# A change to a kernel

A Trainium2 kernel in Tile for eight cores. Each change is traced through the code before it is run; then its result is given, and at the end why.

## The inputs

From the reference program:

~~~python
D_MODEL = 1024
BATCH = 1
SEQ = 128
DEPTH = 2
DEC_BATCH = 1
DEC_SEQ = 1024
PAST_LEN = 256
GRID_W = 64
N_MIXERS = 2
N_GLA_LAYERS = (DEPTH + N_MIXERS - 1) // N_MIXERS
N_FNET_LAYERS = DEPTH // N_MIXERS
GLA_HEADS = 4
GLA_QK = D_MODEL // 2
GLA_V = D_MODEL
GLA_DK = GLA_QK // GLA_HEADS
GLA_DV = GLA_V // GLA_HEADS
GATE_RANK = 16
GATE_TAU = 16.0
CHUNK = 64
GLA_IN = 2 * GLA_QK + 2 * GLA_V + 2 * GATE_RANK
FNET_GROUPS = 4
FNET_GW = D_MODEL // FNET_GROUPS
FFN_DIM = 2816
CONV_W = 3
EPS = 1e-6
kernel_name = "hybrid_gla_fnet_diffusion_step"
_drawn_inputs = setup_float32
def setup_float32(seed: int = 0) -> dict:
    key = jax.random.key(0)
    ks = jax.random.split(key, 24)
    f32 = jnp.float32
    nrm = lambda k, shape, s: jax.random.normal(k, shape, f32) * s
    D = D_MODEL
    return {
        'x_prompt': nrm(ks[0], (BATCH, SEQ, D), 1.0),
        'x_sample': nrm(ks[1], (DEC_BATCH, DEC_SEQ, D), 1.0),
        'state_gla': nrm(ks[2], (DEC_BATCH, N_GLA_LAYERS, 2, GLA_HEADS, GLA_DK, GLA_DV), 0.5),
        'c': nrm(ks[3], (DEC_BATCH, D), 1.0),
        'c_ctx': nrm(ks[4], (D,), 1.0),
        'norm_mix_g': 1.0 + nrm(ks[5], (DEPTH, D), 0.02),
        'norm_ffn_g': 1.0 + nrm(ks[6], (DEPTH, D), 0.02),
        'w_mod': nrm(ks[7], (DEPTH, D, 6 * D), 0.5 * D ** -0.5),
        'b_mod': nrm(ks[8], (DEPTH, 6 * D), 0.02),
        'gla_w_in': nrm(ks[9], (N_GLA_LAYERS, D, GLA_IN), D ** -0.5),
        'gla_w_g2': nrm(ks[10], (N_GLA_LAYERS, 2, GATE_RANK, GLA_QK), GATE_RANK ** -0.5),
        'gla_b_g': nrm(ks[11], (N_GLA_LAYERS, 2, GLA_QK), 0.1),
        'gla_norm_g': 1.0 + nrm(ks[12], (N_GLA_LAYERS, GLA_DV), 0.02),
        'gla_w_o': nrm(ks[13], (N_GLA_LAYERS, GLA_V, D), GLA_V ** -0.5),
        'fnet_w_in': nrm(ks[14], (N_FNET_LAYERS, D, D), D ** -0.5),
        'fnet_w_o': nrm(ks[15], (N_FNET_LAYERS, D, D), D ** -0.5),
        'ffn_w_up': nrm(ks[16], (DEPTH, D, 2 * FFN_DIM), D ** -0.5),
        'ffn_conv_w': nrm(ks[17], (DEPTH, CONV_W, FFN_DIM), CONV_W ** -0.5),
        'ffn_conv_b': nrm(ks[18], (DEPTH, FFN_DIM), 0.02),
        'ffn_w_down': nrm(ks[19], (DEPTH, FFN_DIM, D), FFN_DIM ** -0.5),
        'final_norm_g': 1.0 + nrm(ks[20], (D,), 0.02),
    }
def setup_float32(seed=0):
    import zlib
    import numpy as np
    out = dict(_drawn_inputs(seed))
    spreads = {}
    factors = {'state_gla': 8.0,
     'norm_ffn_g': 7.225,
     'gla_norm_g': 8.0,
     'ffn_conv_b': 8.0,
     'final_norm_g': 2.946}
    for name, (base, spread) in spreads.items():
        noise = np.random.default_rng([zlib.crc32(name.encode()), seed]).standard_normal(out[name].shape)
        drawn = base * np.exp(spread * noise) if base else spread * noise
        out[name] = __import__('jax').numpy.asarray(drawn.astype(out[name].dtype))
    for name, factor in factors.items():
        out[name] = (out[name] * factor).astype(out[name].dtype)
    return out
def setup_inputs():
    return {k: jnp.asarray(v).astype(jnp.bfloat16) for k, v in setup_float32(0).items()}
~~~

## The kernel

This version passes the check below. Parts that the changes do not touch are left out, as marked.

~~~python
import numpy as np
import ml_dtypes
from concourse import bass, mybir
BF = mybir.dt.bfloat16
F32 = mybir.dt.float32
OP = mybir.AluOpType
AF = mybir.ActivationFunctionType
AX = mybir.AxisListType
ALL = [list(range(8))]
C8 = ("core_a", "core_b", "hbm")
T = 144
FB = [(0, 128), (128, 128), (256, 96)]
def input_shard_spec():
    return {
        "x_prompt": (None, C8, None),
        "x_sample": (None, C8, None),
        "state_gla": (None, None, None, ("core_a", "core_b"), None, "hbm"),
        "c": (None, C8),
        "c_ctx": (C8,),
        "w_mod": (None, C8, None),
        "ffn_conv_w": (None, None, C8),
        "ffn_conv_b": (None, C8),
        "ffn_w_down": (None, C8, None),
    }
def _tables():
    p = np.arange(128)
    ident = np.eye(128)
# ... lines 28 to 31 left out
    sb = ((p[:, None] >= np.arange(16)[None, :]) & (p[:, None] < 16)).astype(np.float64)
# ... lines 33 to 41 left out
    small = np.concatenate([ident, ones, mf, mb, sf, sb, ccp, scp, cx, sx], axis=1)
# ... lines 43 to 45 left out
    for par in range(2):
        a2 = 2 * np.pi * ((t[:, None] * (2 * m + par)[None, :]) % 1024) / 1024
        for cs, fn in enumerate((np.cos, np.sin)):
            big[:, :, par, cs, :] = (fn(a2) / 32).reshape(4, 128, 512).transpose(1, 0, 2)
    return small.astype(ml_dtypes.bfloat16), big.reshape(128, 8192).astype(ml_dtypes.bfloat16)
def kernel(tc, ins, outs):
    nc = tc.nc
    V, S, P, G = nc.vector, nc.scalar, nc.tensor, nc.gpsimd
# ... lines 54 to 59 left out
    with tc.sbuf_pool(name="sb", bufs=1) as sp, tc.psum_pool(name="ps", bufs=8) as pp, \
            tc.manual_schedule(engines={ET.PE, ET.Activation, ET.DVE, ET.SP}):
        def sb(shape, dt=BF, name=None, tag=None, bufs=1):
            return sp.tile(shape, dt, name=name, tag=tag or name, bufs=bufs)
        def ps(dt=F32):
            return pp.tile([128, 512 if dt == F32 else 1024], dt, name="ps", tag="ps")
        def ld(out, in_, eng=None, after=None):
            i = (eng or nc.sync).dma_start(out=out, in_=in_)
# ... lines 68 to 73 stand in the diff
                inc = cc.remote_dma_broadcast_einops(dst, src, remote_sem=recv, **{kind: pat})
                cc.wait_inc(recv, inc, acquire=[dst])
        def a2a(dst, src):
            coll(dst, src, "R p S f -> S p R f", "rearrange")
        def ag(dst, src):
            coll(dst, src, "R p f -> S p R f", "repeat")
        def TT(o, a, b, op):
            return V.tensor_tensor(o, a, b, op)
        NLE = "natural_log_exp_and_others"
# ... lines 83 to 93 stand in the diff
        wr = sb([128, 8, 1024], BF, "wr")
        wo = sb([128, 8, 1024], BF, "wo")
        w2 = sb([33, 1024], BF, "w2", tag="A")
        s0 = sb([128, 2, 128], BF, "s0")
# ... lines 98 to 105 stand in the diff
        ld(craw[:, 1:2], ins["c_ctx"][:].rearrange("(p a) -> p a", a=1), nc.scalar)
        ld(wm0[:, 0:2048], ins["w_mod"][0, :, 0:2048])
        ld(xl[:], ins["x_sample"][0])
        ld(cst[:, 0:544], small_d[:, 0:544])
        ld(xc[:], ins["x_prompt"][0], nc.scalar)
        S.preload_act_table_set(SIL)
        ld(vrows[0:96, :], ins["b_mod"][:, :].rearrange("l (b q) -> (l b) q", q=128), nc.scalar)
        ld(vrows[96:112, :], ins["norm_mix_g"][:, :].rearrange("l (b q) -> (l b) q", q=128))
        ld(vrows[112:128, :], ins["norm_ffn_g"][:, :].rearrange("l (b q) -> (l b) q", q=128))
        ld(w2[0:16, 0:512], ins["gla_w_g2"][0, 0])
        ld(w2[16:32, 512:1024], ins["gla_w_g2"][0, 1])
        ld(w2[32:33, :], ins["gla_b_g"][0:1].rearrange("a z k -> a (z k)"))
        ld(wqk[:, :, 1024:1056], wiv[:, :, 3072:3104])
        ident = cst[:, 0:128]
# ... lines 120 to 124 left out
        cxT = cst[:, 1568:1696]
        sxT = cst[:, 1696:1824]
        sc = sb([128, 2], BF, "sc")
        S.activation(sc[:], craw[:], AF.Silu)
        S.preload_act_table_set(NLE)
        MOD = sb([128, 96, 2], F32, "MOD")
# ... lines 131 to 137 stand in the diff
                P.matmul(p[:, (b - b0) * 2:(b - b0) * 2 + 2], w[:, (b % 48) * 128 - cs:(b % 48) * 128 + 128 - cs], sc[:], start=True, stop=True)
            return V.tensor_copy(mp[:, b0:b1, :].rearrange("p a b -> p (a b)"), p[:, 0:(b1 - b0) * 2])
        def mods_ag(b0, b1):
            n = (b1 - b0) * 2
            ag(mall[:, :, 0:n], mp[:, b0:b1, :].rearrange("p a b -> p (a b)"))
        def mods_sum(b0, b1):
            n = (b1 - b0) * 2
            mv = MOD[:, b0:b1, :].rearrange("p a b -> p (a b)")
            V.tensor_reduce(mv, mall[:, :, 0:n].rearrange("p r f -> p f r"), AX.X, OP.add)
# ... lines 147 to 176 stand in the diff
                P.matmul(p[:, 0:w], ones, sqv[:, k, :], start=(k == 0), stop=(k == 7))
            S.activation(out, p[:, 0:w], AF.Ln, bias=epst[:], scale=1.0 / n)
            S.activation(out, out, AF.Exp, scale=-0.5)
        def gain(l, j, goff):
            g = sb([128, 8, 2], F32, f"G{l}{j}")
            b0 = l * 48 + (j + 1) * 8
# ... lines 183 to 198 stand in the diff
                for i in range(group):
                    for k in range(8):
                        P.matmul(p[:, i * wd:(i + 1) * wd], w[:, k, c0 + (b + i) * 128:c0 + (b + i + 1) * 128], rhs(k), start=(k == 0), stop=(k == 7))
                evict(b, p)
        p = ps()
        for k in range(8):
            P.matmul(p[0:32, 0:T], wqk[:, k, 1024:1056], hT[:, k, :], start=(k == 0), stop=(k == 7))
        glr = sb([33, T], BF, "glr")
        V.memset(glr[32:33, :], 1.0)
        V.tensor_copy(glr[0:32, :], p[0:32, 0:T])
        gm = sb([128, 8 * T], F32, "gm", tag="xg")
        gl_ = sb([128, 8 * T], F32, "gl_", tag="yrA")
        PP = sb([128, 2, 4 * T + 1], F32, "PP", tag="u")
        V.memset(PP[:, 0, 0:1], 0.0)
        V.memset(PP[:, 1, 0:1], 0.0)
        for z in range(2):
            for i0 in (0, 2):
                p = ps()
                for i in range(2):
                    s = z * 4 + i0 + i
                    P.matmul(p[:, i * T:(i + 1) * T], w2[:, s * 128:(s + 1) * 128], glr[:], start=True, stop=True)
                c0, c1 = (z * 4 + i0) * T, (z * 4 + i0 + 2) * T
                S.activation(gl_[:, c0:c1], p[:, 0:2 * T], AF.Abs)
                V.tensor_scalar(gm[:, c0:c1], p[:, 0:2 * T], 0.0, None, OP.min)
# ... lines 223 to 239 stand in the diff
        D1, D2, Dd, Dl = DD1[:, 0], DD1[:, 1], DD2[:, 0], DD2[:, 1]
        Dc1 = sb([128, 8, 16], F32, "Dc1")
        Dc2 = sb([128, 8, 16], F32, "Dc2")
        dec = sb([128, 8, 2], F32, "dec")
        EAB = sb([128, 4, 8, 128], BF, "EAB", tag="yrB")
        E1, E2, Ep, Em = EAB[:, 0], EAB[:, 1], EAB[:, 2], EAB[:, 3]
# ... lines 246 to 248 left out
        QS = sb([128, 8, 128], BF, "QS", tag="act", bufs=3)
# ... lines 250 to 253 left out
        r16 = 1.0 / 16
        PSz = [PP[:, z, 0:576].rearrange("p (s t) -> p s t", t=T) for z in range(2)]
        PIz = [PP[:, z, 1:577].rearrange("p (s t) -> p s t", t=T) for z in range(2)]
        bc = lambda ap, n: ap.to_broadcast([128, 4, n])
        zsl = [slice(0, 4), slice(4, 8)]
# ... lines 259 to 264 stand in the diff
            V.tensor_tensor_scan(PP[:, z, 1:577], gm[:, zc], gl_[:, zc], 0.0, OP.add, OP.subtract)
            if z == 0:
                TT(D2[:, zs, :], X[:, :, 0:128], bc(PI_[:, :, 127:128], 128), OP.subtract)
# ... lines 268 to 278 stand in the diff
        M_(KS[:, 0:4, :], kl, E2[:, 0:4, :])
        M_(KSC[:, 0:4, :], kc, Ec2[:, 0:4, :])
        M_(KS[:, 4:8, :], kl, E1[:, 4:8, :])
# ... lines 282 to 345 stand in the diff
        S.activation(El[:, :, 64:128], Dl[:, :, 64:128], AF.Exp, scale=r16)
        S.activation(E1[:, 0:4, :], D1[:, 0:4, :], AF.Exp, scale=r16)
# ... lines 348 to 357 stand in the diff
        M_(KD[:, z0, :], kl, Em[:, z0, :])
        M_(KD[:, z1, :], kl, Ep[:, z1, :])
        M_(XL[:, z0, 0:64], kl[:, :, 0:64], El[:, z0, 0:64])
        M_(XL[:, z0, 64:128], ql[:, :, 64:128], El[:, z0, 64:128])
        M_(XL[:, z1, 0:64], ql[:, :, 0:64], El[:, z1, 0:64])
# ... lines 363 to 372 left out
        for z in range(2):
            p = ps()
            p1 = ps()
            for h in range(4):
                s = 4 * z + h
                P.matmul(p[:, h * 128:(h + 1) * 128], KD[:, s, :], QD[:, s, :], start=True, stop=True)
            for h in range(4):
                s = 4 * z + h
                P.matmul(p1[:, h * 64:(h + 1) * 64], XL[:, s, :], XL[:, s, 64:128] if z == 0 else XL[:, s, 0:64], start=True, stop=True)
            TT(A[:, 4 * z:4 * z + 4, :], p[:].rearrange("p (h t) -> p h t", h=4), mask[z].unsqueeze(1).to_broadcast([128, 4, 128]), OP.mult)
            pv = p1[:, 0:256].rearrange("p (h t) -> p h t", h=4)
            if z == 0:
                S.copy(A[0:64, 0:4, 64:128], pv[0:64])
            else:
                S.copy(A[64:128, 4:8, 0:64], pv[64:128])
        p = ps()
        for s in range(8):
# ... lines 390 to 429 stand in the diff
        S.copy(SsC[:, :, 0:128], Sh[2][:, 0:8, :])
        S.copy(SsC[:, :, 128:256], Sh[3][:, 1:9, :])
# ... lines 432 to 441 stand in the diff
        xg2 = sb([128, 8, T], F32, "xg2", tag="xg")
        HALF = ((0, 64), (64, 80))
        def o_half(hf):
            c0, w = HALF[hf]
            banks = []
            for b0 in ((0,) if hf == 0 else (0, 4)):
                nb = 8 if hf == 0 else 4
                p = ps()
                for bi in range(nb):
# ... lines 451 to 453 left out
                    for z in range(2):
                        P.matmul(p[:, lo:lo + 64], vt[:, blk * 128:(blk + 1) * 128], A[:, 4 * z + h, c0:c0 + 64], start=(z == 0), stop=False)
                    for z in range(2):
                        P.matmul(p[:, lo:lo + 64], SaL[:, blk, z * 128:(z + 1) * 128], QS[:, 4 * z + h, c0:c0 + 64], start=False, stop=(z == 1))
                    if hf == 1:
                        for z in range(2):
                            P.matmul(p[:, lo + 64:lo + 80], vct[:, blk * 128:(blk + 1) * 128], Ac[:, 4 * z + h, :], start=(z == 0), stop=False)
                        for z in range(2):
                            P.matmul(p[:, lo + 64:lo + 80], SaC[:, blk, z * 128:(z + 1) * 128], QC[:, 4 * z + h, :], start=False, stop=(z == 1))
                pv = p[:, 0:nb * w].rearrange("p (b t) -> p b t", b=nb)
                S.activation(osq[:, b0:b0 + nb, c0:c0 + w], pv, AF.Square)
                banks.append((b0, nb, pv))
            p = ps()
            orstd = sb([128, 4, 80], F32, "orstd")
            for h in range(4):
                for a in range(2):
                    P.matmul(p[:, h * w:(h + 1) * w], ones, osq[:, 2 * h + a, c0:c0 + w], start=(a == 0), stop=(a == 1))
            rv = orstd[:, :, 0:w]
            S.activation(rv, p[:, 0:4 * w].rearrange("p (h t) -> p h t", h=4), AF.Ln, bias=epst[:], scale=1.0 / 256)
            S.activation(rv, rv, AF.Exp, scale=-0.5)
            ot = sb([128, 8, 80], F32, "ot", tag="tmp")
            for b0, nb, pv in banks:
                for a in range(2):
                    TT(ot[:, b0 + a:b0 + nb:2, 0:w], pv[:, a:nb:2, :], orstd[:, b0 // 2:(b0 + nb) // 2, 0:w], OP.mult)
            TT(og[:, :, c0:c0 + w], ot[:, :, 0:w], RS[:, :, c0:c0 + w], OP.mult)
        def gadd(hf, d0, nd, pv, l, j):
# ... lines 480 to 482 left out
            TT(tmp[:, 0:nd, 0:64], pv[:, :, 0:64], gt[:, :, 0:1].to_broadcast([128, nd, 64]), OP.mult)
            if hf == 1:
                TT(tmp[:, 0:nd, 64:80], pv[:, :, 64:80], gt[:, :, 1:2].to_broadcast([128, nd, 16]), OP.mult)
            xv = xT[:, d0:d0 + nd, c0:c0 + w]
            TT(xv, tmp[:, 0:nd, 0:w], xv, OP.add)
            S.activation(sq[:, d0:d0 + nd, c0:c0 + w], xv, AF.Square)
        def proj_half(hf, w_, src, evict):
            c0, w = HALF[hf]
            for d0 in ((0,) if hf == 0 else (0, 4)):
                nd = 8 if hf == 0 else 4
                p = ps()
                for i in range(nd):
                    for k in range(8):
                        P.matmul(p[:, i * w:(i + 1) * w], w_[:, k, (d0 + i) * 128:(d0 + i + 1) * 128], src[:, k, c0:c0 + w] if src.shape[2] == T else src[:, k, :], start=(k == 0), stop=(k == 7))
                evict(d0, nd, p[:, 0:nd * w].rearrange("p (d t) -> p d t", d=nd))
        def scaled(hf, out, g, op=OP.mult):
            pass
        def norm_half(hf, gb, dst):
            c0, w = HALF[hf]
            g, bb = gb
            xgv = xg2[:, :, c0:c0 + w]
            TT(xgv[:, :, 0:64], xT[:, :, c0:c0 + 64], g[:, :, 0:1].to_broadcast([128, 8, 64]), OP.mult)
            if hf == 1:
                TT(xgv[:, :, 64:80], xT[:, :, 128:144], g[:, :, 1:2].to_broadcast([128, 8, 16]), OP.mult)
            rs = sb([128, T], F32, "rstd", bufs=2)
            rstd_of(sq[:, :, c0:c0 + w], w, rs[:, 0:w])
            TT(xgv, xgv, rs[:, 0:w].unsqueeze(1).to_broadcast([128, 8, w]), OP.mult)
            TT(dst[:, :, 0:64], xgv[:, :, 0:64], bb[:, :, 0:1].to_broadcast([128, 8, 64]), OP.add)
            if hf == 1:
                TT(dst[:, :, 64:80], xgv[:, :, 64:80], bb[:, :, 1:2].to_broadcast([128, 8, 16]), OP.add)
        hbuf = {}
        def hhalf(hf):
            return sb([128, 8, HALF[hf][1]], BF, f"h{'AB'[hf]}", tag=("vct", "hB")[hf])
        def ffn_in(hf, l, gb):
# ... lines 517 to 520 left out
            ag(H[:], f2(hh[:]))
            return H[:].rearrange("p r (k t) -> p r k t", k=8)
        o_half(0)
        proj_half(0, wo, og, lambda d0, nd, pv: gadd(0, d0, nd, pv, 0, 2))
        o_half(1)
        gb = {}
        def load_up(l):
            wu = sb([128, 8, 2, 352], BF, f"wu{l}", tag="wu")
            src = ins["ffn_w_up"][l].rearrange("(k p) n -> p k n", p=128)
            ld(wu[:, :, 0, :], src[:, :, bass.ds(pid * 352, 352)])
            ld(wu[:, :, 1, :], src[:, :, bass.ds(pid * 352 + 2816, 352)])
            return wu
        def load_down(l):
            wd = sb([128, 3, 1024], BF, f"wd{l}", tag="wd")
# ... lines 535 to 545 stand in the diff
        HB0 = ffn_in(1, 0, gb0)
# ... lines 547 to 556 stand in the diff
                    for k in range(8):
                        lw = wu[:, k, w, o:o + n]
                        if hf == 0:
                            P.matmul(bk[0][0:n, :], lw, H[:, :, k, :], start=(k == 0), stop=(k == 7))
                        else:
# ... lines 562 to 567 stand in the diff
                for i, pa in enumerate(pr[0]):
                    nr = 8 if hf == 0 else 4
                    src = pa[0:n, 0:nr * wt].rearrange("p (r t) -> p r t", t=wt)[:, :, 0:64]
                    dst = act[0:n, i * 4:i * 4 + nr, :]
                    S.activation(dst, src, AF.Identity, bias=cbv, scale=cwv(1))
                    V.scalar_tensor_tensor(dst[:, :, 1:64], src[:, :, 0:63], cwv(0), dst[:, :, 1:64], OP.mult, OP.add)
                    V.scalar_tensor_tensor(dst[:, :, 0:63], src[:, :, 1:64], cwv(2), dst[:, :, 0:63], OP.mult, OP.add)
                if hf == 1:
                    cb = sb([128, 130], F32, "cb")
                    actc = sb([128, 128], F32, "actc", tag="Dc1")
                    V.memset(cb[:, 0:130:129], 0.0)
                    for i, pa in enumerate(pr[0]):
                        S.copy(cb[0:n, 1 + 64 * i:65 + 64 * i].rearrange("p (r t) -> p r t", t=16), pa[0:n, 0:320].rearrange("p (r t) -> p r t", t=80)[:, :, 64:80])
                    S.activation(actc[0:n], cb[0:n, 1:129], AF.Identity, bias=cbv, scale=cwv(1))
                    V.scalar_tensor_tensor(actc[0:n], cb[0:n, 0:128], cwv(0), actc[0:n], OP.mult, OP.add)
                    V.scalar_tensor_tensor(actc[0:n], cb[0:n, 2:130], cwv(2), actc[0:n], OP.mult, OP.add)
# ... lines 584 to 586 left out
                for i, pg in enumerate(pr[1]):
                    nr = 8 if hf == 0 else 4
                    TT(u[0:n, b, i * 4:i * 4 + nr, :], sa[0:n, i * 4:i * 4 + nr, 0:wt], pg[0:n, 0:nr * wt].rearrange("p (r t) -> p r t", t=wt), OP.mult)
        def down_d(hf, wd, u, d, ys, dd, ei):
            wt = HALF[hf][1]
            for i in ((0,) if hf == 0 else (0, 1)):
                nr = 8 if hf == 0 else 4
                p = ps()
                for b, (o, n) in enumerate(FB):
                    P.matmul(p[:, 0:nr * wt], wd[0:n, b, d * 128:(d + 1) * 128], u[0:n, b, 4 * i:4 * i + nr, :].rearrange("p r t -> p (r t)"), start=(b == 0), stop=(b == 2))
                e = (S.copy if (ei + i) % 2 else V.tensor_copy)
                e(ys[:, 4 * i:4 * i + nr, dd * wt:(dd + 1) * wt], p[:, 0:nr * wt].rearrange("p (r t) -> p r t", t=wt))
        def sum_piece(hf, yr, d0, l):
            wt = HALF[hf][1]
            p = ps()
            for r in range(8):
                P.matmul(p[:, 0:4 * wt], ident, yr[:, r, :], start=(r == 0), stop=(r == 7))
            gadd(hf, d0, 4, p[:, 0:4 * wt].rearrange("p (d t) -> p d t", d=4), l, 5)
        def ffn(l, wu, wd, HA, HB, mid_up, mid_down, next_half):
# ... lines 606 to 608 left out
            up_half(0, l, wu, HA, uA)
            mid_up()
            up_half(1, l, wu, HB, uB)
            mid_down()
            Y = []
            for hf in range(2):
# ... lines 615 to 618 left out
                Y.append((YS, YR))
            (YSA, YRA), (YSB, YRB) = Y
            for d in range(8):
                down_d(0, wd, uA, d, YSA[:, d // 4], d % 4, d)
                if d % 4 == 3:
                    a2a(YRA[:, d // 4], YSA[:, d // 4])
            S.preload_act_table_set(NLE)
            for d in range(8):
                down_d(1, wd, uB, d, YSB[:, d // 4], d % 4, d)
                if d % 4 == 3:
                    a2a(YRB[:, d // 4], YSB[:, d // 4])
# ... lines 630 to 635 left out
                sum_piece(1, YRB[:, i], 4 * i, l)
            next_half(1)
        fw = sb([128, 8, 1024], BF, "fw", tag="wqk")
        fo = sb([128, 8, 1024], BF, "fo", tag="wo")
        tab = sb([128, 4, 2, 2, 512], BF, "tab", tag="wv")
# ... lines 641 to 650 stand in the diff
            ag(fall[:], fin[:])
            for z in range(2):
                for h in range(4):
                    ld(outs[2][0, 0, z, h].rearrange("k (a d) -> k a d", a=2), fall[:, 2 * h:2 * h + 2, z * 128:(z + 1) * 128])
# ... lines 655 to 663 stand in the diff
        us = {}
        ur = sb([128, 8, T], BF, "ur", tag="og")
        def fnet_in(hf):
            hh = hhalf(hf)
            norm_half(hf, st["gb"], hh)
            c0, w = HALF[hf]
            u_ = sb([128, 8, w], BF, f"us{hf}", tag=("h", "orstd")[hf])
            proj_half(hf, fw, hh, lambda d0, nd, pv: S.copy(u_[:, d0:d0 + nd, :], pv))
            a2a(ur[:, :, c0:c0 + w], u_[:])
        ffn(0, wu0, wd0, HA0, HB0, mid_up0, mid_down0, fnet_in)
        wd1 = load_down(1)
        wu1 = st["wu"]
        uc = sb([128, 128], BF, "uc", tag="QC")
        V.tensor_copy(uc[:].rearrange("p (r t) -> p r t", t=16), ur[:, :, 128:144])
        pt = ps(BF)
        for r in range(8):
            P.transpose(pt[:, r * 128:(r + 1) * 128], ur[:, r, 0:128], ident)
        pt2 = ps(BF)
        P.transpose(pt2[:, 0:128], uc[:], ident)
# ... lines 683 to 685 left out
        S.copy(uhi[:], pt[:, 512:1024])
        TT(uab[:, 0, :], pt[:, 0:512], uhi[:], OP.add)
        TT(uab[:, 1, :], pt[:, 0:512], uhi[:], OP.subtract)
        S.copy(uct[:], pt2[:, 0:128])
        VS0 = sb([128, 8, 2, 64], BF, "VS0", tag="ysA")
        VS1 = sb([128, 8, 2, 80], BF, "VS1", tag="ysB")
        VR0 = sb([128, 8, 2, 64], BF, "VR0", tag="yrA")
        VR1 = sb([128, 8, 2, 80], BF, "VR1", tag="yrB")
        for cs_ in range(2):
            p = ps()
            P.matmul(p[:, 0:128], uct[:], (cxT, sxT)[cs_], start=True, stop=True)
            V.tensor_copy(VS1[:, :, cs_, 64:80], p[:, 0:128].rearrange("p (r t) -> p r t", t=16))
        f3 = lambda ap: ap.rearrange("p r a t -> p r (a t)")
        for par, VS, VR in ((0, VS0, VR0), (1, VS1, VR1)):
            for cs_ in range(2):
                p = ps()
                for t in range(4):
                    P.matmul(p[:], uab[:, par, t * 128:(t + 1) * 128], tab[:, t, par, cs_, :], start=(t == 0), stop=(t == 3))
                (V.tensor_copy if cs_ else S.copy)(VS[:, :, cs_, 0:64], p[:].rearrange("p (r t) -> p r t", t=64))
            a2a(f3(VR[:]), f3(VS[:]))
        fT = sb([128, 8, T], BF, "fT", tag="RS")
        for par, VR in ((0, VR0), (1, VR1)):
            w = 64 if par == 0 else 80
            for g0 in ((0,) if par == 0 else (0, 2)):
                ng = 4 if par == 0 else 2
                p = ps()
                for gi in range(ng):
                    for o in range(2):
                        n = 0
                        for tb, cs_ in ((ccT, 0), (scT, 1)):
                            for c in range(2):
                                P.matmul(p[:, (gi * 2 + o) * w:(gi * 2 + o + 1) * w], tb[:, c, o * 128:(o + 1) * 128], VR[:, 2 * (g0 + gi) + c, cs_, :], start=(n == 0), stop=(n == 3))
                                n += 1
                pv = p[:, 0:2 * ng * w].rearrange("p (b t) -> p b t", t=w)
                (S.copy if par == 0 or g0 else V.tensor_copy)(fT[:, 2 * g0:2 * g0 + 2 * ng, par:128:2], pv[:, :, 0:64])
                if par:
                    S.copy(fT[:, 2 * g0:2 * g0 + 2 * ng, 128:144], pv[:, :, 64:80])
# ... lines 723 to 727 left out
        def final(hf):
            c0, w = HALF[hf]
            yT = sb([128, 8, w], BF, f"yT{hf}", tag=("vct", "hB")[hf])
            xgv = xg2[:, :, c0:c0 + w]
            TT(xgv, xT[:, :, c0:c0 + w], BM2[:, 0:8].unsqueeze(2).to_broadcast([128, 8, w]), OP.mult)
            rs = sb([128, T], F32, "rstd", bufs=2)
            rstd_of(sq[:, :, c0:c0 + w], w, rs[:, 0:w])
            TT(yT[:], xgv, rs[:, 0:w].unsqueeze(1).to_broadcast([128, 8, w]), OP.mult)
            pt = ps(BF)
            for k in range(8):
                P.transpose(pt[0:w, k * 128:(k + 1) * 128], yT[:, k, :], ident)
            yl = sb([80, 1024], BF, f"yl{hf}", tag="og" if hf == 0 else "RS")
            S.copy(yl[0:w, 0:512], pt[0:w, 0:512])
            V.tensor_copy(yl[0:w, 512:1024], pt[0:w, 512:1024])
            ya = sb([w, 8, 1024], BF, f"ya{hf}", tag="wv" if hf == 0 else "wqk")
# ... lines 743 to 748 left out
~~~

## The check

Each version is built for the chip and then run in the instruction-level simulator with its race detector on. The run must end, and the outputs must be finite and agree with the reference within bounds. A version can fail by a data race, a semaphore race, a deadlock, NaN or inf, wrong values, a read of memory that it has not written, or a refusal by the build. The simulator fills memory that was never written with NaN and refuses most reads of bytes that still belong to an earlier tile. Tile gives a tile its slot at its first write; tiles of one tag take their slots in the order in which the code first writes them, while other ready work may be reordered; a deadlock over slots is found when the kernel is built.

## Change 1, to the kernel above

~~~diff
--- before.py
+++ after.py
@@ -68,6 +68,11 @@
             if after is not None:
                 tc.add_manual_dep(i.ins, after.ins.name, SYNC)
             return i
+        chain = []
+        def ldc(out, in_, n=3):
+            i = ld(out, in_, after=chain[-n] if len(chain) >= n else None)
+            chain.append(i)
+            return i
         def coll(dst, src, pat, kind):
             with tc.collective(replica_groups=ALL, shared_outs=[dst], sems=1) as cc:
                 (recv,) = cc.sems
@@ -83,11 +88,11 @@
         SIL = "silu_and_others"
         cst = sb([128, small_np.shape[1]], BF, "cst")
         xl = sb([128, 1024], BF, "xl", tag="act", bufs=3)
-        xc = sb([16, 1024], BF, "xc", tag="vct")
+        xc = sb([16, 1024], BF, "xc", tag="og")
         craw = sb([128, 2], BF, "craw")
         vrows = sb([128, 128], BF, "vrows")
-        vrows2 = sb([32, 128], BF, "vrows2")
-        cw_rows = sb([18, 128], BF, "cw_rows")
+        vrows2 = sb([10, 128], BF, "vrows2", tag="glr")
+        cwr = sb([8, 352], BF, "cwr")
         wm0 = sb([128, 6144], BF, "wm0")
         wqk = sb([128, 8, 1056], BF, "wqk")
         wv = sb([128, 8, 1024], BF, "wv")
@@ -98,8 +103,13 @@
         epst = sb([128, 1], F32, "epst")
         V.memset(epst[:], 1e-6)
         V.memset(w2[:], 0.0)
-        V.memset(vrows2[:], 0.0)
-        V.memset(cw_rows[:], 0.0)
+        G1 = sb([128, 5632], BF, "G1", tag="wu")
+        vct = sb([128, 1024], BF, "vct")
+        ksct = G1[:, 3200:4224].rearrange("p (a t) -> p a t", a=8)
+        G.memset(ksct, 0.0)
+        G.memset(vct[:], 0.0)
+        ssq = sb([128, 2], F32, "ssq")
+        V.memset(ssq[:], 1.0)
         wiv = ins["gla_w_in"][0].rearrange("(k p) n -> p k n", p=128)
         wov = ins["gla_w_o"][0].rearrange("(k p) n -> p k n", p=128)
         ld(craw[:, 0:1], ins["c"][0].rearrange("(p a) -> p a", a=1), nc.scalar)
@@ -131,7 +141,7 @@
         BM = sb([128, 128], F32, "BM")
         BM2 = sb([128, 64], F32, "BM2")
         mp = sb([128, 96, 2], F32, "mp")
-        mall = sb([128, 8, 96], F32, "mall")
+        mall = sb([128, 8, 112], F32, "mall")
         def mods_part(b0, b1, w, cs):
             p = ps()
             for b in range(b0, b1):
@@ -147,30 +157,47 @@
             TT(MOD[:, b0:b1, :], MOD[:, b0:b1, :], BM[:, b0:b1].unsqueeze(2).to_broadcast([128, b1 - b0, 2]), OP.add)
         ev = mods_part(0, 16, wm0, 0)
         mods_ag(0, 16)
-        for o in (512, 768):
-            ld(wqk[:, :, o:o + 256], wiv[:, :, o:o + 256], after=ev)
+        ld(wqk[:, :, 512:768], wiv[:, :, 512:768], after=ev)
+        ldc(wqk[:, :, 768:1024], wiv[:, :, 768:1024])
         for o in (0, 256, 512, 768):
-            ld(wv[:, :, o:o + 256], wiv[:, :, 1024 + o:1280 + o])
+            ldc(wv[:, :, o:o + 256], wiv[:, :, 1024 + o:1280 + o])
         for o in (0, 256):
-            ld(wqk[:, :, o:o + 256], wiv[:, :, o:o + 256])
-        for o in (0, 256):
-            ld(wr[:, :, o:o + 256], wiv[:, :, 2048 + o:2304 + o])
+            ldc(wqk[:, :, o:o + 256], wiv[:, :, o:o + 256])
+        ldc(s0[:], ins["state_gla"][0, 0, :, 0].rearrange("z k d -> k z d"))
+        for o in (0, 256, 512, 768):
+            ldc(wr[:, :, o:o + 256], wiv[:, :, 2048 + o:2304 + o])
+        ld(vrows2[0:8, :], ins["final_norm_g"][:].rearrange("(b q) -> b q", q=128))
+        ld(vrows2[8:10, :], ins["gla_norm_g"][0].rearrange("(b q) -> b q", q=128))
+        ld(cwr[0:6, :], ins["ffn_conv_w"][:, :, :].rearrange("l t n -> (l t) n"))
+        ld(cwr[6:8, :], ins["ffn_conv_b"][:, :])
+        ldc(wm0[:, 2048:5120], ins["w_mod"][0, :, 2048:5120])
+        for o in (0, 256, 512, 768):
+            ldc(wo[:, :, o:o + 256], wov[:, :, o:o + 256])
         xT = sb([128, 8, T], F32, "xT")
         sq = sb([128, 8, T], BF, "sq")
-        pt = ps(BF)
+        rs0 = sb([128, 2], F32, "rs0")
+        sqf = sq[:].rearrange("p k t -> p (k t)")
+        S.activation(sqf[:, 0:1024], xl[:], AF.Square, accum_out=ssq[:, 0:1])
+        S.activation(sqf[0:16, 0:1024], xc[:], AF.Square, accum_out=ssq[0:16, 1:2])
+        S.activation(rs0[:], ssq[:], AF.Ln, bias=epst[:], scale=1.0 / 1024)
+        S.activation(rs0[:], rs0[:], AF.Exp, scale=-0.5)
+        xnl = sb([128, 1024], BF, "xnl", tag="act", bufs=3)
+        xnc = sb([16, 1024], BF, "xnc", tag="RS")
+        V.tensor_scalar(xnl[:], xl[:], rs0[:, 0:1], None, OP.mult)
+        V.tensor_scalar(xnc[:], xc[:], rs0[0:16, 1:2], None, OP.mult)
+        pn0, pn1, pnc = ps(BF), ps(BF), ps(BF)
         for k in range(8):
-            P.transpose(pt[:, k * 128:(k + 1) * 128], xl[:, k * 128:(k + 1) * 128], ident)
-        pt2 = ps(BF)
+            P.transpose((pn0, pn1)[k // 4][:, (k % 4) * 128:(k % 4 + 1) * 128], xnl[:, k * 128:(k + 1) * 128], ident)
         for k in range(8):
-            P.transpose(pt2[:, k * 16:(k + 1) * 16], xc[:, k * 128:(k + 1) * 128], ident[0:16, 0:16])
-        ptv, pt2v = pt[:].rearrange("p (k t) -> p k t", k=8), pt2[:, 0:128].rearrange("p (k t) -> p k t", k=8)
-        S.activation(sq[:, :, 0:128], ptv, AF.Square)
-        S.activation(sq[:, :, 128:144], pt2v, AF.Square)
-        V.tensor_copy(xT[:, :, 0:128], ptv)
-        V.tensor_copy(xT[:, :, 128:144], pt2v)
+            P.transpose(pnc[:, k * 16:(k + 1) * 16], xnc[:, k * 128:(k + 1) * 128], ident[0:16, 0:16])
         pt = ps(BF)
         P.transpose(pt[:, 0:128], vrows[:], ident)
         V.tensor_copy(BM[:], pt[:, 0:128])
+        px, pxc = ps(BF), ps(BF)
+        for k in range(8):
+            P.transpose(px[:, k * 128:(k + 1) * 128], xl[:, k * 128:(k + 1) * 128], ident)
+        for k in range(8):
+            P.transpose(pxc[:, k * 16:(k + 1) * 16], xc[:, k * 128:(k + 1) * 128], ident[0:16, 0:16])
         def rstd_of(sqv, w, out, n=1024.0):
             p = ps()
             for k in range(8):
@@ -183,16 +210,15 @@
             V.scalar_tensor_tensor(g[:], MOD[:, b0:b0 + 8, :], 1.0, BM[:, goff:goff + 8].unsqueeze(2).to_broadcast([128, 8, 2]), OP.add, OP.mult)
             b1 = l * 48 + j * 8
             return g, MOD[:, b1:b1 + 8, :]
-        rstd = sb([128, T], F32, "rstd", bufs=2)
-        rstd_of(sq, T, rstd[:])
-        xg = sb([128, 8, T], F32, "xg")
-        TT(xg[:], xT[:], rstd[:].unsqueeze(1).to_broadcast([128, 8, T]), OP.mult)
         mods_sum(0, 16)
         g, bb = gain(0, 0, 96)
         hT = sb([128, 8, T], BF, "h")
-        for k in range(8):
-            V.tensor_scalar(hT[:, k, 0:128], xg[:, k, 0:128], g[:, k, 0:1], bb[:, k, 0:1], OP.mult, OP.add)
-            S.activation(hT[:, k, 128:144], xg[:, k, 128:144], AF.Identity, bias=bb[:, k, 1:2], scale=g[:, k, 1:2])
+        for k in range(4):
+            V.tensor_scalar(hT[:, k, 0:128], pn0[:, k * 128:(k + 1) * 128], g[:, k, 0:1], bb[:, k, 0:1], OP.mult, OP.add)
+            S.activation(hT[:, 4 + k, 0:128], pn1[:, k * 128:(k + 1) * 128], AF.Identity, bias=bb[:, 4 + k, 0:1], scale=g[:, 4 + k, 0:1])
+        hct = sb([128, 8, 16], F32, "hct", tag="Dc1")
+        TT(hct[:], pnc[:, 0:128].rearrange("p (k t) -> p k t", k=8), g[:, :, 1:2].to_broadcast([128, 8, 16]), OP.mult)
+        TT(hT[:, :, 128:144], hct[:], bb[:, :, 1:2].to_broadcast([128, 8, 16]), OP.add)
         def proj(w, c0, rhs, nb, evict, group=2, wd=T):
             for b in range(0, nb, group):
                 p = ps()
@@ -223,17 +249,16 @@
             zc = slice(z * 4 * T, (z + 1) * 4 * T)
             S.activation(gl_[:, zc], gl_[:, zc], AF.Exp, scale=-1.0)
             S.activation(gl_[:, zc], gl_[:, zc], AF.Ln, bias=1.0)
+        S.copy(xT[:, :, 0:128], px[:].rearrange("p (k t) -> p k t", k=8))
+        S.copy(xT[:, :, 128:144], pxc[:, 0:128].rearrange("p (k t) -> p k t", k=8))
         qk = sb([128, 8, T], BF, "qk", tag="act", bufs=3)
-        G1 = sb([128, 5632], BF, "G1", tag="wu")
         vT = G1[:, 0:1152].rearrange("p (a t) -> p a t", a=8)
         KS = G1[:, 1152:2176].rearrange("p (a t) -> p a t", a=8)
         kst = G1[:, 2176:3200].rearrange("p (a t) -> p a t", a=8)
-        ksct = G1[:, 3200:4224].rearrange("p (a t) -> p a t", a=8)
         El = G1[:, 4224:5248].rearrange("p (a t) -> p a t", a=8)
         KSC = G1[:, 5248:5376].rearrange("p (a t) -> p a t", a=8)
         hk = lambda k: hT[:, k, :]
         f2 = lambda ap: ap.rearrange("p a t -> p (a t)")
-        V.memset(ksct, 0.0)
         proj(wqk, 512, hk, 4, lambda b, p: S.copy(f2(qk[:, 4 + b:6 + b, :]), p[:, 0:2 * T]))
         DD1 = sb([128, 2, 8, 128], F32, "DD1", tag="HA")
         DD2 = sb([128, 2, 8, 128], F32, "DD2", tag="HB")
@@ -259,6 +284,18 @@
         ql, kl = qk[:, 0:4, 0:128], qk[:, 4:8, 0:128]
         qc, kc = qk[:, 0:4, 128:144], qk[:, 4:8, 128:144]
         M_ = lambda o, a, b: TT(o, a, b, OP.mult)
+        def GD(z):
+            zs, X, PS_, PI_ = zsl[z], (PIz if z == 0 else PSz)[z], PSz[z], PIz[z]
+            GT = lambda o, a, b: G.tensor_tensor(o, a, b, OP.subtract)
+            for i in range(2):
+                GT(Dd[:, zs, 64 * i:64 * i + 64], X[:, :, 64 * i:64 * i + 64], bc(PI_[:, :, 64 * i + 31:64 * i + 32], 64))
+            GT(Dl[:, zs, :], X[:, :, 0:128], bc(PI_[:, :, 63:64], 128))
+            if z == 1:
+                GT(D2[:, zs, :], X[:, :, 0:128], bc(PI_[:, :, 127:128], 128))
+                GT(Dc2[:, zs, :], X[:, :, 128:144], bc(PI_[:, :, 143:144], 16))
+            else:
+                GT(D1[:, zs, :], X[:, :, 0:128], bc(PS_[:, :, 0:1], 128))
+                GT(Dc1[:, zs, :], X[:, :, 128:144], bc(PS_[:, :, 128:129], 16))
         for z in range(2):
             zs, X, PS_, PI_ = zsl[z], (PIz if z == 0 else PSz)[z], PSz[z], PIz[z]
             zc = slice(z * 4 * T, (z + 1) * 4 * T)
@@ -268,11 +305,13 @@
                 TT(Dc2[:, zs, :], X[:, :, 128:144], bc(PI_[:, :, 143:144], 16), OP.subtract)
                 S.activation(E2[:, zs, :], D2[:, zs, :], AF.Exp, scale=-r16)
                 S.activation(Ec2[:, zs, :], Dc2[:, zs, :], AF.Exp, scale=-r16)
+                GD(0)
             else:
                 TT(D1[:, zs, :], X[:, :, 0:128], bc(PS_[:, :, 0:1], 128), OP.subtract)
                 TT(Dc1[:, zs, :], X[:, :, 128:144], bc(PS_[:, :, 128:129], 16), OP.subtract)
                 S.activation(E1[:, zs, :], D1[:, zs, :], AF.Exp, scale=r16)
                 S.activation(Ec1[:, zs, :], Dc1[:, zs, :], AF.Exp, scale=r16)
+                GD(1)
             TT(dec[:, zs, 0:1], PI_[:, :, 127:128], PS_[:, :, 0:1], OP.subtract)
             TT(dec[:, zs, 1:2], PI_[:, :, 143:144], PS_[:, :, 128:129], OP.subtract)
         S.activation(dec[:], dec[:], AF.Exp, scale=r16)
@@ -282,64 +321,51 @@
         M_(KSC[:, 4:8, :], kc, Ec1[:, 4:8, :])
         proj(wv, 0, hk, 8, lambda b, p: S.copy(f2(vT[:, b:2 + b, :]), p[:, 0:2 * T]))
         vt = sb([128, 1024], BF, "vt", tag="act", bufs=3)
-        vct = sb([128, 1024], BF, "vct")
-        V.memset(vct[:], 0.0)
         pk = ps(BF)
         for s in range(8):
             P.transpose(pk[:, s * 128:(s + 1) * 128], KS[:, s, :], ident)
         V.tensor_copy(f2(kst), pk[:])
-        pkc = ps(BF)
-        for s in range(8):
-            P.transpose(pkc[0:16, s * 128:(s + 1) * 128], KSC[:, s, :], ident)
-        V.tensor_copy(f2(ksct[0:16]), pkc[0:16, :])
         pv = ps(BF)
         for b in range(8):
             P.transpose(pv[:, b * 128:(b + 1) * 128], vT[:, b, 0:128], ident)
         V.tensor_copy(vt[:], pv[:])
+        pkc = ps(BF)
+        for s in range(8):
+            P.transpose(pkc[0:16, s * 128:(s + 1) * 128], KSC[:, s, :], ident)
+        S.copy(f2(ksct[0:16]), pkc[0:16, :])
         pvc = ps(BF)
         for b in range(8):
             P.transpose(pvc[0:16, b * 128:(b + 1) * 128], vT[:, b, 128:144], ident)
+        Us2 = sb([128, 2, 8, 130], F32, "Us2", tag="ysA")
+        Ur2 = sb([128, 2, 8, 130], F32, "Ur2", tag="ysB")
+        UsL32, UsC32, UrL32, UrC32 = Us2[:, 0], Us2[:, 1], Ur2[:, 0], Ur2[:, 1]
+        UsC, UrC, UsL, UrL = (t.bitcast(BF) for t in (UsC32, UrC32, UsL32, UrL32))
+        decv = dec[:].rearrange("p (z h) c -> p h z c", z=2)
+        for a in range(2):
+            V.tensor_copy(UsL32[:, a:8:2, 128:130], decv[:, :, :, 0])
+        for h in range(4):
+            p = ps()
+            for z in range(2):
+                P.matmul(p[:, z * 256:(z + 1) * 256], kst[:, 4 * z + h, :], vt[:, h * 256:(h + 1) * 256], start=True, stop=True)
+            o = UsL[:, 2 * h:2 * h + 2, 0:256].rearrange("p a (z d) -> p z a d", z=2)
+            i = p[:].rearrange("p (z a d) -> p z a d", z=2, a=2)
+            (S.copy if h % 2 == 0 else V.tensor_copy)(o, i)
+        a2a(UrL32, UsL32)
         S.copy(vct[0:16, :], pvc[0:16, :])
-        Us32 = sb([128, 8, 260], F32, "Us", tag="ysA")
-        Ur32 = sb([128, 8, 260], F32, "Ur", tag="ysB")
-        Us, Ur = Us32[:].bitcast(BF), Ur32[:].bitcast(BF)
+        for a in range(2):
+            V.tensor_copy(UsC32[:, a:8:2, 128:130], decv[:, :, :, 1])
         for h in range(4):
-            dv = Us32[:, 2 * h:2 * h + 2, 256:260]
-            for a in range(2):
-                V.tensor_copy(dv[:, a, :].rearrange("p (c z) -> p z c", c=2), dec[:].rearrange("p (z h) c -> p h z c", z=2)[:, h])
-        for h in range(4):
-            for ci, (kk, vv) in enumerate(((kst, vt), (ksct, vct))):
-                p = ps()
-                for z in range(2):
-                    P.matmul(p[:, z * 256:(z + 1) * 256], kk[:, 4 * z + h, :], vv[:, h * 256:(h + 1) * 256], start=True, stop=True)
-                o = Us[:, 2 * h:2 * h + 2, ci * 256:ci * 256 + 256].rearrange("p a (z d) -> p z a d", z=2)
-                i = p[:].rearrange("p (z a d) -> p z a d", z=2, a=2)
-                ev = (S.copy if ci == 0 else V.tensor_copy)(o, i)
-        a2a(Ur32[:], Us32[:])
-        for o in (512, 768):
-            ld(wr[:, :, o:o + 256], wiv[:, :, 2048 + o:2304 + o], after=ev)
-        ld(wm0[:, 2048:3072], ins["w_mod"][0, :, 2048:3072])
-        ld(s0[:], ins["state_gla"][0, 0, :, 0].rearrange("z k d -> k z d"))
-        ld(vrows2[0:8, :], ins["final_norm_g"][:].rearrange("(b q) -> b q", q=128))
-        ld(vrows2[8:10, :], ins["gla_norm_g"][0].rearrange("(b q) -> b q", q=128))
-        for l in range(2):
-            ld(vrows2[10 + l * 3:12 + l * 3, :], ins["ffn_conv_b"][l, 0:256].rearrange("(b q) -> b q", q=128))
-            ld(vrows2[12 + l * 3:13 + l * 3, 0:96], ins["ffn_conv_b"][l:l + 1, 256:352])
-            for b, (o, n) in enumerate(FB):
-                ld(cw_rows[l * 9 + b * 3:l * 9 + b * 3 + 3, 0:n], ins["ffn_conv_w"][l, :, o:o + n])
+            p = ps()
+            for z in range(2):
+                P.matmul(p[:, z * 256:(z + 1) * 256], ksct[:, 4 * z + h, :], vct[:, h * 256:(h + 1) * 256], start=True, stop=True)
+            o = UsC[:, 2 * h:2 * h + 2, 0:256].rearrange("p a (z d) -> p z a d", z=2)
+            i = p[:].rearrange("p (z a d) -> p z a d", z=2, a=2)
+            (S.copy if h % 2 == 0 else V.tensor_copy)(o, i)
+        a2a(UrC32, UsC32)
         proj(wqk, 0, hk, 4, lambda b, p: S.mul(f2(qk[:, b:2 + b, :]), p[:, 0:2 * T], 128.0 ** -0.5))
-        for z in range(2):
-            zs, X, PS_, PI_ = zsl[z], (PIz if z == 0 else PSz)[z], PSz[z], PIz[z]
-            for i in range(2):
-                TT(Dd[:, zs, 64 * i:64 * i + 64], X[:, :, 64 * i:64 * i + 64], bc(PI_[:, :, 64 * i + 31:64 * i + 32], 64), OP.subtract)
-            TT(Dl[:, zs, :], X[:, :, 0:128], bc(PI_[:, :, 63:64], 128), OP.subtract)
-            if z == 1:
-                TT(D2[:, zs, :], X[:, :, 0:128], bc(PI_[:, :, 127:128], 128), OP.subtract)
-                TT(Dc2[:, zs, :], X[:, :, 128:144], bc(PI_[:, :, 143:144], 16), OP.subtract)
-            else:
-                TT(D1[:, zs, :], X[:, :, 0:128], bc(PS_[:, :, 0:1], 128), OP.subtract)
-                TT(Dc1[:, zs, :], X[:, :, 128:144], bc(PS_[:, :, 128:129], 16), OP.subtract)
         V.tensor_scalar(Dd, Dd, 640.0, -640.0, OP.min, OP.max)
+        V.tensor_scalar(Dc1[:, 0:4, :], Dc1[:, 0:4, :], -1280.0, None, OP.max)
+        V.tensor_scalar(Dc2[:, 4:8, :], Dc2[:, 4:8, :], 1280.0, None, OP.min)
         S.activation(Ep, Dd, AF.Exp, scale=r16)
         S.activation(Em, Dd, AF.Exp, scale=-r16)
         S.activation(El[:, :, 0:64], Dl[:, :, 0:64], AF.Exp, scale=-r16)
@@ -348,10 +374,31 @@
         S.activation(E2[:, 4:8, :], D2[:, 4:8, :], AF.Exp, scale=-r16)
         S.activation(Ec1[:, 0:4, :], Dc1[:, 0:4, :], AF.Exp, scale=r16)
         S.activation(Ec2[:, 4:8, :], Dc2[:, 4:8, :], AF.Exp, scale=-r16)
-        V.tensor_scalar(Dc1[:, 0:4, :], Dc1[:, 0:4, :], -1280.0, None, OP.max)
-        V.tensor_scalar(Dc2[:, 4:8, :], Dc2[:, 4:8, :], 1280.0, None, OP.min)
         S.activation(Ecd[:, 0:4, :], Dc1[:, 0:4, :], AF.Exp, scale=-r16)
         S.activation(Ecd[:, 4:8, :], Dc2[:, 4:8, :], AF.Exp, scale=r16)
+        ShL = [sb([128, 9, 128], F32, f"ShL{i}", tag=("xg", "u")[i]) for i in range(2)]
+        ShC = sb([128, 2, 9, 128], F32, "ShC", tag="ysA")
+        Sh = [ShL[0], ShL[1], ShC[:, 0], ShC[:, 1]]
+        SsLC = sb([128, 2, 8, 256], BF, "SsLC", tag="HA")
+        SsL, SsC = SsLC[:, 0], SsLC[:, 1]
+        Sall = sb([128, 2, 8, 256], BF, "Sall", tag="yrA")
+        fin = sb([128, 256], BF, "fin")
+        dcv = (UrL32[:, :, 128:130], UrC32[:, :, 128:130])
+        V.tensor_copy(Sh[0][:, 0, :], s0[:, 0, :])
+        V.tensor_copy(Sh[1][:, 8, :], s0[:, 1, :])
+        V.memset(Sh[2][:, 0, :], 0.0)
+        V.memset(Sh[3][:, 8, :], 0.0)
+        S.copy(SsL[:, 0, 0:128], s0[:, 0, :])
+        S.copy(SsL[:, 7, 128:256], s0[:, 1, :])
+        def chain_step(ch, c):
+            src, dst, u = (c, c + 1, c) if ch % 2 == 0 else (8 - c, 7 - c, 7 - c)
+            V.scalar_tensor_tensor(Sh[ch][:, dst, :], Sh[ch][:, src, :], dcv[ch // 2][:, u, ch % 2:ch % 2 + 1], (UrL, UrC)[ch // 2][:, u, (ch % 2) * 128:(ch % 2) * 128 + 128], OP.mult, OP.add)
+        for c in range(7):
+            for ch in range(2):
+                chain_step(ch, c)
+            S.copy(SsL[:, c + 1, 0:128], Sh[0][:, c + 1, :])
+            ev = S.copy(SsL[:, 6 - c, 128:256], Sh[1][:, 7 - c, :])
+        a2a(Sall[:, 0], SsL)
         z0, z1 = zsl
         M_(QD[:, z0, :], ql, Ep[:, z0, :])
         M_(QD[:, z1, :], ql, Em[:, z1, :])
@@ -390,40 +437,18 @@
             P.matmul(p[0:16, s * 16:(s + 1) * 16], KDC[:, s, :], QC[:, s, :], start=True, stop=True)
         for z in range(2):
             TT(Ac[0:16, 4 * z:4 * z + 4, :], p[0:16, 64 * z:64 * z + 64].rearrange("p (h t) -> p h t", h=4), mask16[z][0:16].unsqueeze(1).to_broadcast([16, 4, 16]), OP.mult)
-        ShL = sb([128, 2, 9, 128], F32, "ShL", tag="HB")
-        ShC = sb([128, 2, 9, 128], F32, "ShC", tag="ysA")
-        Sh = [ShL[:, 0], ShL[:, 1], ShC[:, 0], ShC[:, 1]]
-        SsLC = sb([128, 2, 8, 256], BF, "SsLC", tag="HA")
-        SsL, SsC = SsLC[:, 0], SsLC[:, 1]
-        Sall = sb([128, 2, 8, 256], BF, "Sall", tag="yrA")
-        fin = sb([128, 256], BF, "fin")
-        dcv = Ur32[:, :, 256:260]
-        V.tensor_copy(Sh[0][:, 0, :], s0[:, 0, :])
-        V.tensor_copy(Sh[1][:, 8, :], s0[:, 1, :])
-        V.memset(Sh[2][:, 0, :], 0.0)
-        V.memset(Sh[3][:, 8, :], 0.0)
-        S.copy(SsL[:, 0, 0:128], s0[:, 0, :])
-        S.copy(SsL[:, 7, 128:256], s0[:, 1, :])
-        def chain_step(ch, c):
-            src, dst, u = (c, c + 1, c) if ch % 2 == 0 else (8 - c, 7 - c, 7 - c)
-            V.scalar_tensor_tensor(Sh[ch][:, dst, :], Sh[ch][:, src, :], dcv[:, u, ch:ch + 1], Ur[:, u, ch * 128:ch * 128 + 128], OP.mult, OP.add)
-        for c in range(7):
-            for ch in range(2):
-                chain_step(ch, c)
-            S.copy(SsL[:, c + 1, 0:128], Sh[0][:, c + 1, :])
-            ev = S.copy(SsL[:, 6 - c, 128:256], Sh[1][:, 7 - c, :])
-        a2a(Sall[:, 0], SsL)
         S.preload_act_table_set(SIL)
-        for o in (0, 256, 512, 768):
-            ld(wo[:, :, o:o + 256], wov[:, :, o:o + 256], after=ev)
-        evm = mods_part(16, 24, wm0, 0)
         RS = sb([128, 8, T], BF, "RS")
         proj(wr, 0, hk, 8, lambda b, p: S.activation(f2(RS[:, b:b + 2, :]), p[:, 0:2 * T], AF.Silu))
         S.preload_act_table_set(NLE)
         pt = ps(BF)
-        P.transpose(pt[:, 0:32], vrows2[:], ident[0:32, 0:32])
-        P.transpose(pt[:, 32:50], cw_rows[:], ident[0:18, 0:18])
-        V.tensor_copy(BM2[:, 0:50], pt[:, 0:50])
+        P.transpose(pt[:, 0:10], vrows2[:], ident[0:10, 0:10])
+        for b, (o, n) in enumerate(FB):
+            P.transpose(pt[0:n, 10 + 8 * b:18 + 8 * b], cwr[:, o:o + n], ident[0:8, 0:8])
+        V.tensor_copy(BM2[:, 0:26], pt[:, 0:26])
+        V.tensor_copy(BM2[0:96, 26:34], pt[0:96, 26:34])
+        mods_part(16, 40, wm0, 0)
+        mods_ag(16, 40)
         for c in range(8):
             for ch in range(2, 4):
                 chain_step(ch, c)
@@ -432,10 +457,9 @@
         a2a(Sall[:, 1], SsC)
         V.tensor_copy(fin[:, 0:128], Sh[2][:, 8, :])
         V.tensor_copy(fin[:, 128:256], Sh[3][:, 0, :])
-        mods_ag(16, 24)
-        for b in range(8):
-            V.tensor_scalar(RS[:, b, :], RS[:, b, :], BM2[:, 8 + b % 2:9 + b % 2], None, OP.mult)
-        mods_sum(16, 24)
+        for b in range(2):
+            V.tensor_scalar(RS[:, b:8:2, :], RS[:, b:8:2, :], BM2[:, 8 + b:9 + b], None, OP.mult)
+        mods_sum(16, 40)
         SaL, SaC = Sall[:, 0], Sall[:, 1]
         og = sb([128, 8, T], BF, "og")
         osq = W3[:, 0:1152].rearrange("p (a t) -> p a t", a=8)
@@ -535,11 +559,7 @@
             ld(wd[:, 0:2, :], ins["ffn_w_down"][l, 0:256].rearrange("(b p) n -> p b n", p=128))
             ld(wd[0:96, 2, :], ins["ffn_w_down"][l, 256:352, :])
             return wd
-        ld(wm0[:, 3072:5120], ins["w_mod"][0, :, 3072:5120])
         wu0 = load_up(0)
-        mods_part(24, 40, wm0, 0)
-        mods_ag(24, 40)
-        mods_sum(24, 40)
         gb0 = gain(0, 3, 112)
         HA0 = ffn_in(0, 0, gb0)
         proj_half(1, wo, og, lambda d0, nd, pv: gadd(1, d0, nd, pv, 0, 2))
@@ -547,10 +567,12 @@
         S.preload_act_table_set(SIL)
         ld(wm0[:, 5120:6144], ins["w_mod"][0, :, 5120:6144])
         wd0 = load_down(0)
+        gate = []
+        epst2 = ssq[:, 0:1]
         def up_half(hf, l, wu, H, u):
             for b, (o, n) in enumerate(FB):
-                cwv = lambda t: BM2[0:n, 32 + l * 9 + b * 3 + t:33 + l * 9 + b * 3 + t]
-                cbv = BM2[0:n, 10 + l * 3 + b:11 + l * 3 + b]
+                cwv = lambda t: BM2[0:n, 10 + b * 8 + l * 3 + t:11 + b * 8 + l * 3 + t]
+                cbv = BM2[0:n, 16 + b * 8 + l:17 + b * 8 + l]
                 pr = []
                 for w in range(2):
                     bk = [ps()] if hf == 0 else [ps(), ps()]
@@ -562,6 +584,8 @@
                             for i in range(2):
                                 P.matmul(bk[i][0:n, 0:320], lw, H[:, 4 * i:4 * i + 4, k, :], start=(k == 0), stop=(k == 7))
                     pr.append(bk)
+                if hf == 0 and b == 2:
+                    gate.append(S.copy(epst2, epst[:]))
                 act = sb([128, 8, 64], F32, "act", tag="act", bufs=3)
                 sa = sb([128, 8, 80], BF, "sa", bufs=2)
                 wt = HALF[hf][1]
@@ -641,10 +665,7 @@
         wm1 = sb([128, 6144], BF, "wm1", tag="wr")
         fall = sb([128, 8, 256], BF, "fall", tag="ysA")
         def mid_up0():
-            mods_part(40, 48, wm0, 0)
-            mods_ag(40, 48)
-            mods_sum(40, 48)
-            ld(wm1[:], ins["w_mod"][1])
+            ld(wm1[:], ins["w_mod"][1], after=gate[0])
             ld(fw[:], ins["fnet_w_in"][0].rearrange("(k p) n -> p k n", p=128))
             ld(tab[:].rearrange("p a b c d -> p (a b c d)"), big_d[:, :])
             ld(cst[:, 544:1824], small_d[:, 544:1824])
@@ -655,9 +676,10 @@
             ld(fo[:], ins["fnet_w_o"][0].rearrange("(k p) n -> p k n", p=128))
         st = {}
         def mid_down0():
+            mods_part(40, 48, wm0, 0)
             mods_part(48, 96, wm1, 0)
-            mods_ag(48, 96)
-            mods_sum(48, 96)
+            mods_ag(40, 96)
+            mods_sum(40, 96)
             st["gb"] = gain(1, 0, 104)
             st["gb2"] = gain(1, 3, 120)
             st["wu"] = load_up(1)
~~~

### Trace

1. The hunks in order, without judgement.
 - `ldc`: new DMA helper; each load gets a manual dependency on the load three back in `chain`.
 - Tiles: `xc` moves to tag "og", `vrows2` becomes [10,128] with `tag="glr"`, and `cwr` [8,352] replaces `cw_rows`.
 - `G1` (tag "wu") and `vct` are made early, with GpSimd memsets; `ssq` is new.
 - `mall` grows to 112 columns.
 - Loads: `s0`, all of `wr`, `vrows2`, `cwr`, `wm0[:, 2048:5120]` and `wo` move ahead of the first norm.
 - Norm: row statistics by `accum_out`, then `xnl` (tag "act"), `xnc` (tag "RS"), banks `pn0, pn1, pnc, px, pxc`, and `hct` (tag "Dc1").
 - `xT` copies move after the gate; `ksct` memset is removed there.
 - `GD(z)` on GpSimd replaces the DVE differences.
 - `Us2`/`Ur2` split the state exchange in two; `ShL` becomes two tiles (tags "xg", "u"); the first chain moves up.
 - `vrows2`/`cwr` transposes, `BM2` columns, and the `mods_*` ranges 16–40 and 40–96 change.
 - `gate`/`epst2` order the `wm1` load.

2. The `ldc` chain. The first call has `len(chain) = 0`, so there is no edge. The fourth waits on chain[-3], which is the first. Each edge points backwards at a load already issued on the same SP queue. Those loads target `wqk`, `wv`, `s0`, `wr`, `wm0` and `wo`, none of which needs a result from later code. The backward edges close the question.

3. `xc` in tag "og" and `xnc` in tag "RS". Last readers are the `pxc` and `pnc` transposes, both before `og` and `RS` are first written. On PE these precede the projections that feed `RS` and `og`. No cycle there.

4. `vrows2` in tag "glr". `sb` uses `tag=tag or name` and `bufs=1`, so `vrows2` and `glr = sb([33, T], BF, "glr")` share one slot. Which is written first?
 The old `V.memset(vrows2[:], 0.0)` is removed. The first write is now `ld(vrows2[0:8, :], ins["final_norm_g"]...)`, after the `wr` loads and before `xT` is made. The first write of `glr` is `V.memset(glr[32:33, :], 1.0)`, after `hT` is complete. By code order, `vrows2` takes the slot first.

5. When does `vrows2` give the slot back? Its printed reader is `P.transpose(pt[:, 0:10], vrows2[:], ident[0:10, 0:10])`, placed after `proj(wr, 0, hk, 8, ...)`. The release cannot precede that read. So `V.memset(glr[32:33, :], 1.0)` waits for this transpose.
 What stands before the transpose on PE? `P.matmul(p[:, i * T:(i + 1) * T], w2[:, s * 128:(s + 1) * 128], glr[:], ...)`, eight times, in the gate loop. Each reads `glr`, and so waits for the memset and for `V.tensor_copy(glr[0:32, :], p[0:32, 0:T])`.
 `tc.manual_schedule(engines={ET.PE, ET.Activation, ET.DVE, ET.SP})` keeps PE in the written order, so the transpose cannot be moved ahead of the matmuls.

6. Can anything break that loop? A second slot would, but both calls leave `bufs` at 1. A later first write of `vrows2` would, but its two loads go out by plain `ld` with no `after`, on `nc.sync`, in the SP queue, and the code writes them before `glr`. Letting the memset pass would require giving `glr` the one slot while the transpose has still to read `vrows2`. The loop is: memset of `glr` → release of `vrows2` → PE transpose → PE gate matmul → memset of `glr`. The data confirm it independently: even `KS`, the chain and `RS` sit behind DVE, which is itself stopped at the memset. The suspicion holds on every schedule.

7. "act" with three slots: `xl`, `xnl`, `qk`, then `vt`. `vt` reuses the slot of `xl` or `xnl`; `xl` is last read by the `px` transposes early on PE. `xnl` is last read by the `pn0`/`pn1` transposes. This closes.

8. PSUM: `pn0, pn1, pnc, pt, px, pxc` are six banks. The `glr` projection takes one and the gate loop four, and `pt` is released by the `BM` copy and the `pn*` by the `hT` writes. `px`/`pxc` are freed by the `S.copy` into `xT` after the loop, without needing another bank. Eight suffice.

9. `GD` on GpSimd. Operands are `PP` and the `DD1`, `DD2`, `Dc1`, `Dc2` tiles in SBUF, so the rule of the Trainium skill's PSUM page that GpSimd cannot touch PSUM is kept. For z=0 GpSimd writes `D1[:, 0:4]` while DVE writes `D2[:, 0:4]`; for z=1 the roles swap. The regions are disjoint and cover what the later `Exp` calls read.

10. State exchange. `UsL32` is [128,8,130] fp32, which as bf16 is 260 columns: 0:256 hold the state and fp32 128:130 the decay, bf16 256:260. No overlap. `decv[:, :, :, 0]` is [128,4,2], matching `[:, a:8:2, 128:130]`. `Us2` is 2·8·130·4 = 8320 bytes, as the old 8·260·4.
 `ShC` reuses "ysA" after the second `a2a` has read `Us2`; its first DVE write comes later than those copies. `ShL` takes "xg" from `gm` and "u" from `PP`, whose readers precede in code. `SsLC` takes "HA" from `DD1`, last read by the `Exp` calls printed before it.

11. `BM2` and the modulations. Block b starts at 10+8b: weight row l·3+t at 10+8b+3l+t, bias at 16+8b+l; these match `cwv` and `cbv`. For b=2 only partitions 0–95 are transposed and copied. `mods_ag(40, 96)` has 56·2 = 112 columns, the new `mall` width. `wm0[:, 2048:5120]` covers blocks 16–39. `gate[0]` is appended in `up_half(0)` before `mid_up()` runs. All close.

12. Ranking. The only fault found is the one-slot tag "glr": steps 4 to 6 give a cycle that no schedule allowed by the manual order avoids. It is met when the slots are assigned, before any value is computed. The forecast is a deadlock over slots, found at the build.

Verdict before the run: it deadlocks (chance of passing: 3 in 100).

### Result

The version deadlocked.

~~~text
concourse.bass_interp.DeadlockException: Deadlock detected!
Tile glr_277 (needed by I-278, InstMemset from kernel.py::233) is waiting for a slot of tag 'glr' (without tag= or offset=, a tile's tag is its name) of pool 'sb' (bufs=1); all of that tag's slots are held by vrows2_116.
Tile wu0_1041 (needed by I-1042, InstDMACopy from kernel.py::67) is waiting for a slot of tag 'wu' of pool 'sb' (bufs=1); all of that tag's slots are held by G1_128.
If the tiles on a line above must be live at the same time, raise bufs= for their tag or give some of them another tag.
Core 0, ins I-279, InstTensorCopy from kernel.py::234 deadlocked waiting for instruction I-278, InstMemset from kernel.py::233 to start in instruction I-279
Core 0, ins I-283, InstMemset from kernel.py::238 deadlocked waiting for instruction I-279, InstTensorCopy from kernel.py::234 to start in instruction I-283
Core 0, ins I-284, InstMemset from kernel.py::239 deadlocked waiting for instruction I-283, InstMemset from kernel.py::238 to start in instruction I-284
Core 0, ins I-286, InstMatmult from kernel.py::245 deadlocked waiting for instruction I-278, InstMemset from kernel.py::233 to complete in instruction I-286
Core 0, ins I-286, InstMatmult from kernel.py::245 deadlocked waiting for instruction I-279, InstTensorCopy from kernel.py::234 to complete in instruction I-286
Core 0, ins I-287, InstMatmult from kernel.py::245 deadlocked waiting for instruction I-278, InstMemset from kernel.py::233 to complete in instruction I-287
Core 0, ins I-287, InstMatmult from kernel.py::245 deadlocked waiting for instruction I-279, InstTensorCopy from kernel.py::234 to complete in instruction I-287
Core 0, ins I-287, InstMatmult from kernel.py::245 deadlocked waiting for instruction I-286, InstMatmult from kernel.py::245 to start in instruction I-287
Core 0, ins I-288, InstActivation from kernel.py::247 deadlocked waiting for instruction I-287, InstMatmult from kernel.py::245 to complete in instruction I-288
[cut]
~~~

## Trying a fix

Steps 4 to 6 found it: the message's glr_277, stopped at line 233, wants the one "glr" slot held by vrows2_116. The wait of wu0_1041 on G1_128 is downstream. vrows2 needs a slot whose next tile comes after its transpose; "fin" offers one.

~~~diff
--- before.py
+++ after.py
@@ -92,5 +92,5 @@
         craw = sb([128, 2], BF, "craw")
         vrows = sb([128, 128], BF, "vrows")
-        vrows2 = sb([10, 128], BF, "vrows2", tag="glr")
+        vrows2 = sb([10, 128], BF, "vrows2", tag="fin")
         cwr = sb([8, 352], BF, "cwr")
         wm0 = sb([128, 6144], BF, "wm0")
~~~

The memset of glr meets a free slot. fin is first written on DVE after the BM2 copy that needs the vrows2 transpose, so that handover runs forward. vrows2 takes 256 bytes per partition and fin 512, so the slot does not grow. The six early PSUM banks, the "act" rotation and the reuse of "xg", "u" and "ysA" also run forward. A fault behind the deadlock, or in lines left out, remains the main risk. Chance of passing: 85 in 100.

The patched version passed the check.

The run confirms the handover: `vrows2` no longer holds the slot of `glr`, and the wait of `wu0_1041` was only downstream. The patch cures the fault for the check; the patched version was not run on a chip. It adds no order, since the first DVE write of `fin` already followed the `BM2` copy, and it gives up no part of the change. Moving `glr` to tag "fin" instead looks possible too, but no run tested it.

## Why change 1 failed

The deciding rule is one of the check's stated rules: a tile gets its slot at its first write, so with one buffer the tile written later waits until the earlier one has had its last use, here the read by the transpose. Before the change `vrows2` had no `tag=`, so `sb` gave it a slot under its own name, and `glr` waited for no reader of it. The version then passed with the transpose late on PE.

On a chip. The build stops while the instructions are being ordered, so no program exists and nothing reaches a chip.

The trace in hindsight. The verdict was right. Steps 4 to 6 decided it.

Step 6 has a false aside, "The data confirm it independently": the transpose reads only `vrows2` and `ident`, and the matmuls of `proj(wr, 0, hk, 8, ...)` read `wr` and `hT`, none of it from `glr`. The loop is closed by the written order of PE, and not by those operands.

Step 8 says that the `pn*` banks are released "by the `hT` writes"; `pnc` is read by `TT(hct[:], pnc[:, 0:128]...)`, which writes `hct`. Its bank count stands.

The other closures are supported by the patched version, which passed and keeps those lines.

To carry over. When a tile is moved onto another tile's one-buffer tag, check that the earlier-written tile's last reader does not itself wait, through data, slots or the manual engine order, for an instruction that needs the later tile.
